# A change to a kernel

A Trainium2 kernel in raw Bass. Each change is traced through the code before it is run; then its result is given, and at the end why.

## The inputs

From the reference program:

~~~python
D_MODEL = 1024
BATCH = 1
SEQ = 512
DEPTH = 1
CHUNK = 64
N_META = 16
D_CONV = D_MODEL // 4
CONV_WIDTH = 31
N_Q_HEADS = 8
N_KV_HEADS = 2
HEAD_DIM = 64
D_ATTN = N_Q_HEADS * HEAD_DIM
D_KV = N_KV_HEADS * HEAD_DIM
WINDOW = 128
N_PREV_CHUNKS = WINDOW // CHUNK - 1
N_HGRN_HEADS = 4
HGRN_DIM = 64
D_HGRN = N_HGRN_HEADS * HGRN_DIM
D_MIX = D_CONV + D_ATTN + D_HGRN
IN_SPLITS = (2 * D_CONV, D_ATTN, D_KV, D_KV, D_HGRN, D_HGRN, D_HGRN, D_HGRN)
D_IN_PROJ = 2 * D_CONV + D_ATTN + 2 * D_KV + 4 * D_HGRN
N_GROUPS = 4
EXPERTS_PER_GROUP = 8
N_EXPERTS = N_GROUPS * EXPERTS_PER_GROUP
TOP_K = 2
D_EXPERT = D_MODEL // 4
EPS = 1e-6
kernel_name = "hymba_chunked_conv_swa_hgrn2_hmoe"
_drawn_inputs = setup_inputs
def setup_inputs(seed: int = 0) -> dict:
    key = jax.random.key(seed)
    ks = jax.random.split(key, 24)
    def n(k, shape, scale):
        return scale * jax.random.normal(k, shape, jnp.float32)
    return {
        "x": n(ks[0], (BATCH, SEQ, D_MODEL), 1.0),
        "meta_tokens": n(ks[1], (N_META, D_MODEL), 1.0),
        "mix_norm": 1.0 + n(ks[2], (DEPTH, D_MODEL), 0.02),
        "w_in": n(ks[3], (DEPTH, D_MODEL, D_IN_PROJ), D_MODEL ** -0.5),
        "conv_dw_w": n(ks[4], (DEPTH, CONV_WIDTH, D_CONV), CONV_WIDTH ** -0.5),
        "conv_dw_b": n(ks[5], (DEPTH, D_CONV), 0.02),
        "conv_ln_g": 1.0 + n(ks[6], (DEPTH, D_CONV), 0.02),
        "conv_ln_b": n(ks[7], (DEPTH, D_CONV), 0.02),
        "attn_sinks": n(ks[8], (DEPTH, N_Q_HEADS), 0.5),
        "hgrn_lb_logits": n(ks[9], (DEPTH, D_HGRN), 0.5),
        "hgrn_norm_g": 1.0 + n(ks[10], (DEPTH, D_HGRN), 0.02),
        "w_out": n(ks[11], (DEPTH, D_MIX, D_MODEL), D_MIX ** -0.5),
        "ffn_norm": 1.0 + n(ks[12], (DEPTH, D_MODEL), 0.02),
        "w_router_group": n(ks[13], (DEPTH, D_MODEL, N_GROUPS), D_MODEL ** -0.5),
        "b_router_group": n(ks[14], (DEPTH, N_GROUPS), 0.01),
        "w_router_expert": n(ks[15], (DEPTH, D_MODEL, N_EXPERTS), D_MODEL ** -0.5),
        "b_router_expert": n(ks[16], (DEPTH, N_EXPERTS), 0.01),
        "w_exp_gate": n(ks[17], (DEPTH, N_EXPERTS, D_MODEL, D_EXPERT), D_MODEL ** -0.5),
        "w_exp_up": n(ks[18], (DEPTH, N_EXPERTS, D_MODEL, D_EXPERT), D_MODEL ** -0.5),
        "w_exp_down": n(ks[19], (DEPTH, N_EXPERTS, D_EXPERT, D_MODEL), D_EXPERT ** -0.5),
        "final_norm": 1.0 + n(ks[20], (D_MODEL,), 0.02),
    }
def setup_inputs(seed=0):
    import zlib
    import numpy as np
    out = dict(_drawn_inputs(seed))
    spreads = {}
    factors = {'conv_ln_g': 9.369,
     'conv_ln_b': 3.949,
     'attn_sinks': 15.319,
     'hgrn_norm_g': 11.845,
     'b_router_group': 11.442,
     'b_router_expert': 12.745,
     'final_norm': 8.67,
     'ffn_norm': 2.673}
    for name, (base, spread) in spreads.items():
        noise = np.random.default_rng([zlib.crc32(name.encode()), seed]).standard_normal(out[name].shape)
        drawn = base * np.exp(spread * noise) if base else spread * noise
        out[name] = __import__('jax').numpy.asarray(drawn.astype(out[name].dtype))
    for name, factor in factors.items():
        out[name] = (out[name] * factor).astype(out[name].dtype)
    return out
~~~

## The kernel

This version passes the check below. Parts that the changes do not touch are left out, as marked.

~~~python
import numpy as np
import concourse.bass as bass
from concourse import mybir
from collections import namedtuple
from contextlib import ExitStack
F32 = mybir.dt.float32
I32 = mybir.dt.int32
U32 = mybir.dt.uint32
ALU = mybir.AluOpType
ACT = mybir.ActivationFunctionType
AX = mybir.AxisListType.X
P = 128
# ... lines 13 to 159 left out
def trunk(nc, x, w_in, attn_sinks, w_out, ffn_norm, w_router_group, b_router_group, w_router_expert,
          b_router_expert, final_norm, w_exp, turned, params, table, normed, expert_out, resid, out):
    ctx = ExitStack()
    with ctx:
# ... lines 164 to 168 left out
        bank = [bank_pair[i // 2][:, i % 2 * 512:(i % 2 + 1) * 512] for i in range(8)]
# ... lines 170 to 228 left out
        sums_in.update(hg=qT[:, 0:3, :].rearrange("p c t -> p (c t)"), q0=w_sums[:, 0:PARTS], q1=w_sums[:, PARTS:])
# ... lines 230 to 280 left out
        a_step = sem("a_step"); v_step = sem("v_step")
# ... lines 282 to 285 left out
        o_done = sem("o_done"); o_taken = sem("o_taken"); osq_done = sem("osq_done"); ms_done = sem("ms_done"); orstd = sem("orstd"); y_h = sem("y_h")
# ... lines 287 to 335 left out
        both = cut(cst, NT * NE).rearrange("p (j n) -> p j n", j=NT)
# ... lines 337 to 433 left out
        def mixer_sync(sp):
# ... lines 435 to 460 left out
            sp.wait_ge(y_h, 2)
# ... lines 462 to 487 left out
        def mixer_scalar(act):
# ... lines 489 to 587 left out
            src = pbank("vm")
            for j in range(1, NT):
                nc.scalar.activation(vp[HD:HD + META, j, :], src[0:META, 0:P], ACT.Copy).then_inc(a_step, 1); an[0] += 1
            nc.scalar.activation(vm[0:META, :], src[0:META, 0:P], ACT.Copy).then_inc(a_step, 1); an[0] += 1
            for ti in range(2):
                s = src[32 * ti + 32:32 * ti + 32 + META, :]
                nc.scalar.activation(v2m[0:META, ti, :], s[:, 0:HD], ACT.Copy).then_inc(a_step, 1); an[0] += 1
                last = nc.scalar.activation(v2m[HD:HD + META, ti, :], s[:, HD:P], ACT.Copy)
                if ti == 0:
                    last.then_inc(a_step, 1); an[0] += 1
                else:
                    last.then_inc(evac, 1)
            first_tile("hg", ACT.Copy)
            def keys_turned(half):
                for ti in range(2):
                    src = bank[5 + ti][half * HD:half * HD + HD, :].rearrange("p (r h e) -> p r h e", r=4, h=2)
                    for hp in range(2):
                        nc.scalar.activation(k2[hp * HD:hp * HD + HD, half::2, ti, :], src[:, :, hp, :], ACT.Copy).then_inc(k2_a, 1)
            act.wait_ge(kbT, 2)
            keys_turned(0)
            first_copy("q0")
            keys_turned(1)
            src = bank[7][0:META, 0:256].rearrange("p (i h e) -> p i h e", i=2, h=2)
            for hp in range(2):
                nc.scalar.activation(k2m[hp * HD:hp * HD + META, :, :], src[:, :, hp, :], ACT.Copy).then_inc(k2_a, 1)
            first_tile("q0", ACT.Copy)
            first_copy("q1")
            first_tile("q1", ACT.Copy)
            act.wait_ge(cen_done, 2)
            nc.scalar.activation(osq, mixT[:, 0:2, :], ACT.Square).then_inc(conv_factor, 1)
            act.wait_ge(conv_means, 2)
            act.wait_ge(lev_w, len(LEVELS))
            step(nc.scalar.activation(ed[0][:, 0, :], bank[7][:, :], ACT.Ln, bias=eps))
            nc.scalar.activation(ed[0][:, 0, :], ed[0][:, 0, :], ACT.Exp, scale=-0.5).then_inc(conv_factor, 1)
            act.wait_ge(cnorm, 2)
            for i in range(2):
                nc.scalar.activation(mixT[:, i, :], mixT[:, i, :], ACT.Silu, scale=cols[:, 72 + i:73 + i],
                                     bias=cols[:, 74 + i:75 + i]).then_inc(y_c, 1)
            act.wait_ge(parts_added, added_count("hg", C21))
            act.wait_ge(first_out, FAST.index("hg"))
            nc.scalar.activation(mixT[:, 6:8, :], mixT[:, 6:8, :], ACT.Silu).then_inc(y_c, 1)
            act.preload_act_table_set("natural_log_exp_and_others")
            def head_squares(ti):
                act.wait_ge(o_taken, ti + 1)
                nc.scalar.activation(qf[:, ti, :], o_sb[:, ti, :], ACT.Square).then_inc(osq_done, 1)
            def head_factor(ti):
                act.wait_ge(ms_done, ti + 1)
                step(nc.scalar.activation(o_factor[:, ti, :], bank[7][:, :], ACT.Ln, bias=eps))
                nc.scalar.activation(o_factor[:, ti, :], o_factor[:, ti, :], ACT.Exp, scale=-0.5).then_inc(orstd, 1)
            def probs(u):
                act.wait_ge(s_ready, u + 1)
                i = u % 3
                for h in range(4):
                    lo = HD if u < 2 else 0
                    nc.scalar.activation(sc[i][:, h, lo:], sc[i][:, h, lo:], ACT.Exp, bias=mx[i][:, h:h + 1],
                                         accum_out=rs[i][:, h:h + 1]).then_inc(a_step, 1); an[0] += 1
                nc.scalar.activation(es[i], es[i], ACT.Exp).then_inc(p_exp, 1)
            def tile_a(u):
                act.wait_ge(pT, u + 1)
                if u >= 1:
                    act.wait_ge(pv, u)
                lo = META if u < 2 else HD + META
                nc.scalar.activation(pa[0:lo, :], bank[5][0:lo, :], ACT.Copy).then_inc(pa_ready, 1)
            def heads_out(u):
                act.wait_ge(pv, u + 1)
                p, g = u // 2, u % 2
                if u == 0:
                    act.wait_ge(cnorm, 2)
                src = bank[4][:, 0:256].rearrange("p (i t) -> p i t", i=2)
                nc.scalar.activation(mixT[:, 2 + 2 * g:4 + 2 * g, p * P:(p + 1) * P], src, ACT.Copy).then_inc(y_a, 1)
            def second_norm(j):
                act.wait_ge(h2_done, 2 * j + 2)
                step(nc.scalar.activation(xf[:, j, :], xr[j], ACT.Square, accum_out=ss[:, j:j + 1]))
                step(nc.scalar.activation(rstd[:, j:j + 1], ss[:, j:j + 1], ACT.Ln, bias=eps, scale=1.0 / D))
                nc.scalar.activation(rstd[:, j:j + 1], rstd[:, j:j + 1], ACT.Exp, scale=-0.5).then_inc(fstat, 1)
            def router_half(j):
                act.wait_ge(xfT, 2 * j + 2)
                src = bank[TURN_BANK[j, 1]][:, :].rearrange("p (k t) -> p k t", k=4)
                nc.scalar.activation(mixT[:, 4:8, j * P:(j + 1) * P], src, ACT.Copy).then_inc(hfT_a, 1)
            U = 2 * NT
# ... lines 668 to 686 stand in the diff
                    second_norm(u // 2 - 2)
            router_half(2)
            second_norm(2)
            second_norm(3)
            def weights():
                act.wait_ge(wdiff, 1)
                nc.scalar.activation(gexp, gexp, ACT.Exp).then_inc(wexp, 1)
                act.wait_ge(wdiff, 2)
                nc.scalar.activation(wd, wd, ACT.Exp).then_inc(wexp, 1)
                act.preload_act_table_set("silu_and_others")
            return weights
        def mixer_vector(dve):
            vn = [0]
            def step(ins):
                vn[0] += 1
                ins.then_inc(v_step, 1)
                dve.wait_ge(v_step, vn[0])
            def mark(ins):
                vn[0] += 1
                ins.then_inc(v_step, 1)
                return vn[0]
            V = nc.vector
            V.memset(warm, 0.0).then_inc(warm_ready, 1)
            mark(V.memset(glu[:, :, 0:TAPS - 1], 0.0))
            mark(V.memset(vp[:, :, :], 0.0))
            def gate_weights(i):
                dve.wait_ge(d_gate[i], 16)
                for k in range(GATE_KS[i].start, GATE_KS[i].stop):
                    w = w_in_sb[:, k, C_GATE:C_GATE + 256]
                    V.tensor_scalar(w, w, cols[:, 62 + k:63 + k], None, ALU.mult).then_inc(gate_w, 1)
            def square_added(k):
                dve.wait_ge(squared, k + 1)
                if k >= 2:
                    dve.wait_ge(sq_added, k - 1)
                V.tensor_tensor(hT[:, 0, :], hT[:, 0, :], hT[:, k, :], ALU.add).then_inc(sq_added, 1)
            def weight_sum(n, i):
                f, c0 = FAST.index(n), FAST_COL[n]
                a11, a21 = (w_in_sb[:, 0:KH, c0 + j * P:c0 + (j + 1) * P] for j in range(2))
                a12, a22 = (w_in_sb[:, KH:KT, c0 + j * P:c0 + (j + 1) * P] for j in range(2))
                s1, s2, s4 = (w_parts[f][:, j] for j in range(3))
                before = 4 * f
                if i == 0:
                    dve.wait_ge(d_win[LOAD_OF["q" if n[0] == "q" else n]], 16)
                    V.tensor_tensor(s1, a21, a22, ALU.add).then_inc(sums_ready, 1)
                elif i == 1:
                    dve.wait_ge(sums_ready, before + 1)
                    V.tensor_tensor(s2, s1, a11, ALU.subtract).then_inc(sums_ready, 1)
                elif i == 2:
                    V.tensor_tensor(a21, a11, a21, ALU.subtract).then_inc(sums_ready, 1)
                else:
                    dve.wait_ge(sums_ready, before + 2)
                    V.tensor_tensor(s4, a12, s2, ALU.subtract).then_inc(sums_ready, 1)
            def weight_sums(n, part=range(4)):
                for i in part:
                    weight_sum(n, i)
            def add_part(n, o):
                if o == U2:
                    dve.wait_ge(first_copied, FAST.index(n) + 1)
                elif o == C22:
                    dve.wait_ge(parts_added, added_count(n, S15))
                elif o == C12:
                    dve.wait_ge(parts_added, added_count(n, U2))
                dve.wait_ge(part_made, part_count(n, (P6, P5, P7, P3, P4)[o]))
                part = part_bank(n, "BCBCB"[o])[:, lead_of(n) if o == C21 else META:EDGE]
                p1 = head_of(n, 1)
                dst = (tail_of(n, 0), tail_of(n, 1), tail_of(n, 1), tail_of(n, 0), p1)[o]
                other = p1[:, META - lead_of(n):] if o in (U2, S15) else dst
                if n[0] == "q":
                    V.scalar_tensor_tensor(out=dst, in0=part, scalar=HD ** -0.5, in1=other, op0=ALU.mult, op1=ALU.add).then_inc(parts_added, 1)
                else:
                    V.tensor_tensor(dst, part, other, ALU.add).then_inc(parts_added, 1)
            tap = [0]
            last = [0, 0]
            def conv(count):
                for t in range(tap[0], tap[0] + count):
                    for i in range(2):
                        src = glu[:, i, META + t:META + t + SEQ]
                        w = cols[:, 2 * t + i:2 * t + i + 1]
                        if t == 0:
                            last[i] = mark(V.tensor_scalar(mixT[:, i, :], src, w, cols[:, 70 + i:71 + i], ALU.mult, ALU.add))
# ... lines 767 to 891 left out
            for c in range(1, NC_):
                u = bank[c // 4][:, (c % 4) * P:(c % 4) * P + P].rearrange("p (i e) -> p i e", i=2)
                for i in range(2):
# ... lines 895 to 899 left out
                    elif c < NC_ - 1:
# ... lines 901 to 903 left out
            def biased(u):
                dve.wait_ge(s_done, u + 1)
                p, g, i = u // 2, u % 2, u % 3
                if u >= 3:
                    dve.wait_ge(pT, u - 2)
                lo = HD if p == 0 else 0
                dist = cst[:, K_DIST + p * DW + lo:K_DIST + (p + 1) * DW]
                for h in range(4):
                    s = bank[2 * (u % 2) + h % 2][:, (h // 2) * DW + lo:(h // 2 + 1) * DW]
                    mark(V.scalar_tensor_tensor(out=sc[i][:, h, lo:], in0=dist, scalar=2.0 ** -(4 * g + h + 1), in1=s,
                                                op0=ALU.mult, op1=ALU.add))
                dve.wait_ge(v_step, vn[0])
                if u < 2:
                    dve.wait_ge(d_sink, 16)
                step(V.tensor_reduce(mx[i], sc[i][:, :, lo:], AX, ALU.max))
                step(V.tensor_tensor(mx[i], mx[i], sink[:, 4 * g:4 * g + 4], ALU.max))
                step(V.tensor_scalar(mx[i], mx[i], -1.0, None, ALU.mult))
                V.tensor_tensor(es[i], mx[i], sink[:, 4 * g:4 * g + 4], ALU.add).then_inc(s_ready, 1)
            def normal(u):
                i = u % 3
                lo = HD if u < 2 else 0
                dve.wait_ge(p_exp, u + 1)
                step(V.tensor_tensor(rs[i], rs[i], es[i], ALU.add))
                step(V.reciprocal(rs[i], rs[i]))
                V.tensor_tensor(sc[i][:, :, lo:], sc[i][:, :, lo:], rs[i].unsqueeze(2).to_broadcast([P, 4, DW - lo]), ALU.mult)\
                    .then_inc(p_ready, 1)
            def tile_b(u):
                dve.wait_ge(pT, u + 1)
                if u >= 1:
                    dve.wait_ge(pv, u)
                V.tensor_copy(pb, bank[6][:, :]).then_inc(pb_ready, 1)
            def hgrn_take(ti):
                dve.wait_ge(o_done, ti + 1)
                V.tensor_copy(o_sb[:, ti, :], bank[7][:, :]).then_inc(o_taken, 1)
            def hgrn_out(ti):
                dve.wait_ge(orstd, ti + 1)
                dve.wait_ge(y_c, 3)
                step(V.tensor_tensor(o_sb[:, ti, :], o_sb[:, ti, :], o_factor[:, ti, :], ALU.mult))
                V.scalar_tensor_tensor(out=mixT[:, 6 + ti, :], in0=o_sb[:, ti, :], scalar=cols[:, 76 + ti:77 + ti],
                                       in1=mixT[:, 6 + ti, :], op0=ALU.mult, op1=ALU.mult).then_inc(y_h, 1)
            add_part("q1", C22)
            for n in range(2 * (nl + 1)):
# ... lines 946 to 966 left out
                if n == SCORES_AT + 1:
                    biased(0)
                if n == 2 * nl:
                    normal(0)
            hgrn_take(0)
            biased(1)
# ... lines 973 to 1000 left out
                for j in js:
                    dve.wait_ge(fstat, j + 1)
                    after(j, V.scalar_tensor_tensor(out=logit[:, j, :], in0=logits_in[:, j * NR:(j + 1) * NR], scalar=rstd[:, j:j + 1],
                                                    in1=rbias[:, :], op0=ALU.mult, op1=ALU.add))
                for j in js:
                    ready(j)
                    after(j, V.tensor_reduce(gm[:, j:j + 1], logit[:, j, 0:NG], AX, ALU.max))
                for j in js:
                    ready(j)
                    after(j, V.scalar_tensor_tensor(out=t4[:, j, :], in0=logit[:, j, 0:NG], scalar=gm[:, j:j + 1], in1=falling[:, 0:NG],
                                                    op0=ALU.is_equal, op1=ALU.mult))
                for j in js:
                    ready(j)
                    after(j, V.tensor_reduce(t_max[:, j:j + 1], t4[:, j, :], AX, ALU.max))
                for j in js:
                    ready(j)
                    after(j, V.tensor_scalar(oh4[:, j, :], t4[:, j, :], t_max[:, j:j + 1], -2 * NEG, ALU.is_equal, ALU.mult))
                for j in js:
                    ready(j)
                    after(j, V.scalar_tensor_tensor(out=groups_of(ev[:, j, :]),
                                                    in0=oh4[:, j, :].unsqueeze(2).to_broadcast([P, NG, EPG]), scalar=NEG,
                                                    in1=groups_of(logit[:, j, NG:]), op0=ALU.add, op1=ALU.min))
                for m, oh in ((m1, oh1), (m2, oh2)):
                    for j in js:
                        ready(j)
                        after(j, V.tensor_reduce(m[:, j:j + 1], ev[:, j, :], AX, ALU.max))
                    for j in js:
                        ready(j)
                        after(j, V.scalar_tensor_tensor(out=t32[:, j, :], in0=ev[:, j, :], scalar=m[:, j:j + 1], in1=falling,
                                                        op0=ALU.is_equal, op1=ALU.mult))
                    for j in js:
                        ready(j)
                        after(j, V.tensor_reduce(t_max[:, j:j + 1], t32[:, j, :], AX, ALU.max))
                    if m is m1:
                        for j in js:
                            ready(j)
                            after(j, V.tensor_scalar(oh[:, j, :], t32[:, j, :], t_max[:, j:j + 1], None, ALU.is_equal))
                        for j in js:
                            ready(j)
                            after(j, V.scalar_tensor_tensor(out=ev[:, j, :], in0=oh[:, j, :], scalar=3 * NEG, in1=ev[:, j, :],
                                                            op0=ALU.mult, op1=ALU.add))
                for j in js:
                    ready(j)
                    V.scalar_tensor_tensor(out=both[:, j, :], in0=t32[:, j, :], scalar=t_max[:, j:j + 1], in1=oh1[:, j, :],
                                           op0=ALU.is_equal, op1=ALU.add).then_inc(picks, 1)
                for j in js:
                    after(j, V.tensor_scalar(oh2[:, j, :], t32[:, j, :], t_max[:, j:j + 1], None, ALU.is_equal))
            def build_codes():
                mark(V.memset(code[:, SLOTS:], float((ROWS_B // 32 << 9) + (4 * LIGHT_COL - AT_LIGHT << 12))))
                for c, ps in enumerate(REST):
                    for n, e in enumerate(ps):
                        mark(V.memset(code[:, e:e + 1], float((ROWS_B // 32 << 9) + (rest_row(c, n) // 32 << 12) + (AT_REST + c << 14) + ROWS_B - ROWS_A)))
                step(V.memset(cap, 32.0))
                mark(V.tensor_copy(code_last[:, SLOTS:], code[:, SLOTS:]))
                mark(V.tensor_scalar(code_last[:, 0:SLOTS], code[:, 0:SLOTS], float(ROWS_A - ROWS_B), None, ALU.add))
            def early_rows():
                dve.wait_ge(ranks, 1)
                step(V.tensor_tensor(early_of, picked[:, :, 0:ET, 0:SLOTS],
                                     rank_early[:, :, 0:SLOTS].unsqueeze(1).to_broadcast([P, 2, ET, SLOTS]), ALU.mult))
                odd = slice(1, SLOTS, 2)
                for k, ins in ((0, mark), (1, step)):
                    ins(V.scalar_tensor_tensor(out=early_of[:, k, :, odd], in0=picked[:, k, 0:ET, odd], scalar=float(ROWS_A - 1),
                                               in1=early_of[:, k, :, odd], op0=ALU.mult, op1=ALU.subtract))
                step(V.tensor_reduce(early_row, early_of, AX, ALU.add))
                by_row = [P, 2 * ET, ROWS_A]
                V.tensor_tensor(early_slot, cst[:, K_IOTA:K_IOTA + ROWS_A].unsqueeze(1).to_broadcast(by_row),
                                early_row.rearrange("p k j -> p (k j)").unsqueeze(2).to_broadcast(by_row), ALU.is_equal).then_inc(match, 1)
            def early_index():
                dve.wait_ge(slots, 1)
                step(V.tensor_scalar(idx_es, bank[2][:, 0:EARLY], float(FAR), None, ALU.add))
                V.tensor_scalar(idx_eg, idx_es, FAR + SEQ - 1, None, ALU.bitwise_and).then_inc(routed, 1)
            def early_known():
                mark(V.tensor_tensor(rank[:, 0:ET, :], rank_early, code.unsqueeze(1).to_broadcast([P, ET, NE]), ALU.add))
                mark(V.tensor_scalar(beyond_early, bank[2][:, EARLY:EARLY + SLOTS], -float(ROWS_A), 0.0, ALU.add, ALU.max))
                mark(V.tensor_scalar(cap[:, 0:SLOTS], bank[2][:, EARLY:EARLY + SLOTS], float(ROWS_B), None, ALU.add))
                step(V.tensor_reduce(placed, picked[:, :, 0:ET, 0:SLOTS], AX, ALU.add))
                step(V.scalar_tensor_tensor(out=placed, in0=early_row, scalar=float(ROWS_A), in1=placed, op0=ALU.is_lt, op1=ALU.mult))
                step(V.scalar_tensor_tensor(out=placed, in0=early_row, scalar=0.0, in1=placed, op0=ALU.is_ge, op1=ALU.mult))
                step(V.scalar_tensor_tensor(out=tok2[:, :, 0:ET], in0=placed, scalar=0.0, in1=tok2[:, :, 0:ET],
                                            op0=ALU.is_equal, op1=ALU.mult))
# ... lines 1081 to 1099 stand in the diff
                    V.tensor_tensor(wr, wr, ffn_gain.unsqueeze(2).to_broadcast([P, KT, NR]), ALU.mult).then_inc(wr_ready, 1)
                    mark(V.tensor_scalar(falling, cst[:, K_IOTA:K_IOTA + NE], -1.0, float(NE), ALU.mult, ALU.add))
                    build_codes()
                if u == U - 1:
                    router_half(0)
                if u >= 5 and u % 2 == 1:
                    normed_rows((u - 5) // 2)
            residual(5)
            router_half(1)
            router_half(2)
            for k in range(2):
                mark(V.tensor_scalar(tok2[:, k], cst[:, K_TOK:K_TOK + NT], float(k * SEQ - FAR), None, ALU.add))
            normed_rows(2)
            select(range(ET), bank[0], ET)
            dve.wait_ge(picks, ET)
            dve.wait_ge(v_step, vn[0])
            step(V.tensor_tensor(sum3, both[:, 0, :], both[:, 1, :], ALU.add))
            mark(V.tensor_tensor(early_val, picked[:, :, 0:ET, 0:SLOTS],
                                 tok2[:, :, 0:ET].unsqueeze(3).to_broadcast([P, 2, ET, SLOTS]), ALU.mult))
            step(V.tensor_tensor(sum3, sum3, both[:, 2, :], ALU.add))
            mark(V.memset(sum3_late[:, 0:SLOTS], 0.0))
            mark(V.tensor_copy(sum3_late[:, SLOTS:], sum3[:, SLOTS:]))
            residual(6)
            early_rows()
            router_half(3)
            early_index()
            early_known()
            residual(7)
            router_half(3, 1)
            select([NT - 1], bank[6], NT)
            dve.wait_ge(v_step, vn[0])
            V.tensor_tensor(gexp, logit[:, :, 0:NG], gm.unsqueeze(2).to_broadcast([P, NT, NG]), ALU.subtract).then_inc(wdiff, 1)
            V.tensor_tensor(wd, m2, m1, ALU.subtract).then_inc(wdiff, 1)
            normed_rows(3)
            mark(V.memset(first[:, 0:1], 0.0))
            mark(V.memset(quarter[:, 0:SLOTS], 0.0))
            mark(V.memset(quarter[:, SLOTS:RING], 1.0))
            mark(V.memset(packed[:, 0:SLOTS], 0.0))
            mark(V.memset(packed[:, SLOTS:RING], float(8 * (4 * (MID_COL - LIGHT_COL) + AT_LIGHT) + 1)))
            def sort_in():
                count, rank_last, count_col = bank[7][:, 0:NE], bank[7][:, NE:2 * NE], bank[7][0:NE, 2 * NE:2 * NE + 1]
                fixed = slice(0, SLOTS)
                dve.wait_ge(counts, 1)
                mark(V.scalar_tensor_tensor(out=key_col[0:NE, :], in0=count_col, scalar=float(NE), in1=cst[0:NE, K_KEYC:K_KEYC + 1],
                                            op0=ALU.mult, op1=ALU.add))
                mark(V.scalar_tensor_tensor(out=key, in0=count, scalar=float(NE), in1=cst[:, K_KEY:K_KEY + NE],
                                            op0=ALU.mult, op1=ALU.add))
                first_rest = slice(0, len(REST[0]))
                mark(V.scalar_tensor_tensor(out=rest_rank, in0=rank_last[:, first_rest], scalar=1.0, in1=both[:, ET, first_rest],
                                            op0=ALU.add, op1=ALU.mult))
                mark(V.scalar_tensor_tensor(out=late_by, in0=rank_last[:, fixed], scalar=float(ROWS_B), in1=beyond_early,
                                            op0=ALU.is_ge, op1=ALU.mult))
                mark(V.tensor_tensor(short, count, cap, ALU.subtract))
                step(V.tensor_tensor(rank[:, ET, :], rank_last, code_last, ALU.add))
                V.tensor_scalar(above[0:NE, :], key[0:NE, :], key_col[0:NE, :], None, ALU.is_lt).then_inc(order_in, 1)
                step(V.scalar_tensor_tensor(out=rest_rank[:, FROM_END], in0=both[:, ET, FROM_END], scalar=float(ROWS_B + 1),
                                            in1=rest_rank[:, FROM_END], op0=ALU.mult, op1=ALU.subtract))
                by_rest = [P, len(REST[0]), ROWS_B]
                V.tensor_tensor(rest_is.rearrange("p (e r) -> p e r", e=len(REST[0])),
                                cst[:, K_IOTA + 1:K_IOTA + 1 + ROWS_B].unsqueeze(1).to_broadcast(by_rest),
                                rest_rank.unsqueeze(2).to_broadcast(by_rest), ALU.is_equal).then_inc(rest_in, 1)
                mark(V.tensor_tensor(rank[:, ET, fixed], rank[:, ET, fixed], late_by, ALU.add))
                mark(V.scalar_tensor_tensor(out=short[:, fixed], in0=short[:, fixed], scalar=0.0, in1=beyond_early,
                                            op0=ALU.max, op1=ALU.add))
            def order():
                o = slice(RING, NE)
                p_in = bank[7][:, o]
                dve.wait_ge(ordered, 1)
                mark(V.tensor_scalar(quarter[:, o], p_in, float(AT_MID), 2.0, ALU.is_lt, ALU.mult))
                mark(V.tensor_scalar(t_l[:, o], p_in, -float(MID_LESS), 0.0, ALU.add, ALU.min))
                step(V.tensor_copy(pos_col[0:NE, :], bank[7][0:NE, NCOL:NCOL + 1]))
                mark(V.scalar_tensor_tensor(out=t_h[:, o], in0=p_in, scalar=-float(HEAVY_LESS), in1=quarter[:, o], op0=ALU.add, op1=ALU.mult))
                mark(V.scalar_tensor_tensor(out=quarter[:, o], in0=p_in, scalar=float(AT_LIGHT), in1=quarter[:, o], op0=ALU.is_lt, op1=ALU.add))
                step(V.tensor_tensor(packed[:, o], p_in, t_l[:, o], ALU.add))
                V.tensor_scalar(here[0:NE, :], cst[0:NE, K_IOTA:K_IOTA + NE], pos_col[0:NE, :], None, ALU.is_equal).then_inc(order_in, 1)
            def experts():
                dve.wait_ge(ordered, 2)
                V.tensor_copy(tab[0:1, 1 + MORE:1 + MORE + NE], bank[7][0:1, 0:NE]).then_inc(tables, 1)
            def words():
                o = slice(RING, NE)
# ... lines 1180 to 1265 left out
        def mixer_tensor(pe):
# ... lines 1267 to 1295 left out
            def fast_part(n, o):
# ... lines 1297 to 1304 left out
                elif o == P6:
# ... lines 1306 to 1308 left out
                elif o == P5:
# ... lines 1310 to 1312 left out
                elif o == P2:
                    pe.wait_ge(first_copied, f + 1)
                    w, h, out_b = w_hi[:, :, one], h_hi[:, :, first:EDGE], acc[0][:, first:EDGE]
                elif o == P7:
# ... lines 1317 to 1319 left out
                elif o == P3:
# ... lines 1321 to 1400 left out
            def scores(u):
                p, g, i = u // 2, u % 2, u % 2
                if u >= 2:
                    pe.wait_ge(s_ready, u - 1)
                lo = 0 if p else HD
                k0 = p * KW + lo - HD
                for pair in range(2):
                    for h in range(2):
                        s = slice(h * HD, h * HD + HD)
                        ins = T.matmul(bank[2 * i + h][:, pair * DW + lo:(pair + 1) * DW], qT[s, 2 * g + pair, p * P:(p + 1) * P],
                                       keys[g][s, k0:k0 + DW - lo], start=True, stop=True)
                ins.then_inc(s_done, 1)
            def hgrn_output(ti):
                if ti == 0:
                    pe.wait_ge(conv_factor, 2)
                    pe.wait_ge(g_used, 2 * nl + 1)
                else:
                    pe.wait_ge(orstd, ti)
                for c in range(NC_):
                    t = slice(c * CHUNK, (c + 1) * CHUNK)
                    halves = [slice(hp * HD, hp * HD + HD) for hp in range(2)]
                    for s in halves:
                        T.matmul(bank[7][s, t], v2[s, c, ti, :], A[s, ti, t], start=True, stop=False)
                    for s in halves:
                        ins = T.matmul(bank[7][s, t], state[s, c, ti, :], qb[s, ti, t], start=False, stop=True)
                ins.then_inc(o_done, 1)
            nl = len(LEVELS)
            pe.wait_ge(kf_steps, 2)
            pe.wait_ge(parts_added, added_count("q0", C21))
            for n in range(2 * (nl + 1)):
                ti, l = n % 2, (nl - n // 2)
                if l < nl:
                    pe.wait_ge(lev_w, l + 1)
                if n >= 2:
                    pe.wait_ge(g_used, n - 1)
                for c in range(NC_):
                    for hp in range(2):
                        s = slice(hp * HD, hp * HD + HD)
                        t = slice(c * CHUNK, (c + 1) * CHUNK)
                        if l == nl:
                            kk, qq = kf[s, ti, META + c * CHUNK:META + (c + 1) * CHUNK], qf[s, ti, t]
                        else:
                            kk = qq = lev[l][s, ti, t]
                        ins = T.matmul(bank[2 + n % 2][s, t], kk, qq, start=True, stop=True)
                ins.then_inc(g_done, 1)
                if n == MEANS_AT:
                    conv_sums()
                if n == SQUARES_AT:
                    conv_squares()
                if n == SCORES_AT:
                    pe.wait_ge(state_done, 1)
                    scores(0)
                if n == LAST_PART_AT:
                    fast_part("q1", 6)
            def hgrn_means(ti):
                pe.wait_ge(osq_done, ti + 1)
                T.matmul(bank[7][:, :], cst[:, K_HEAD:K_HEAD + P], qf[:, ti, :], start=True, stop=True).then_inc(ms_done, 1)
            def turn(u):
                pe.wait_ge(p_ready, u + 1)
                i = u % 3
                if u >= 1:
                    pe.wait_ge(pa_ready, u)
                    pe.wait_ge(pb_ready, u)
                lo = HD if u < 2 else 0
                for h in range(4):
                    T.transpose(bank[5][0:HD + META - lo, h * P:(h + 1) * P], sc[i][:, h, lo:HD + META], ident)
                    ins = T.transpose(bank[6][:, h * P:(h + 1) * P], sc[i][:, h, HD + META:], ident)
                ins.then_inc(pT, 1)
            def values(u):
                p, g = u // 2, u % 2
                pe.wait_ge(pa_ready, u + 1)
                pe.wait_ge(pb_ready, u + 1)
                if u >= 1:
                    pe.wait_ge(y_a, u)
                e = slice(g * HD, g * HD + HD)
                pa_of, pb_of = (a.rearrange("p (r h t) -> p h r t", r=2, h=2) for a in (pa, pb))
                outs = [bank[4][h * HD:h * HD + HD, 0:2 * P].rearrange("p (r t) -> p r t", r=2) for h in range(2)]
                for h, o in enumerate(outs):
                    if p == 0:
                        T.matmul(o, vm[0:META, e], pa_of[0:META, h], start=True, stop=False)
                    else:
                        T.matmul(o, vp[0:HD + META, p, e], pa_of[0:HD + META, h], start=True, stop=False)
                for h, o in enumerate(outs):
                    ins = T.matmul(o, va[:, p, e], pb_of[:, h], start=False, stop=True)
                ins.then_inc(pv, 1)
            def project(i, ks=range(KT)):
# ... lines 1487 to 1493 stand in the diff
                    pe.wait_ge(d_wout[n], 16)
# ... lines 1495 to 1500 stand in the diff
                    ins.then_inc(oproj, 1)
            def router_turn(j, n):
                pe.wait_ge(h2_done, 2 * j + n + 1)
                for k in range(4):
                    ins = T.transpose(bank[TURN_BANK[j, n]][:, k * P:(k + 1) * P], xr[j][:, (4 * n + k) * P:(4 * n + k + 1) * P], ident)
                ins.then_inc(xfT, 1)
            def router(j, out_b, ks):
                if j == 0:
                    pe.wait_ge(wr_ready, 1)
                for k in ks:
                    src = h_low[:, k, :] if j == NT - 1 and k < 4 else mixT[:, k, j * P:(j + 1) * P]
                    ins = T.matmul(out_b[:, j * NR:(j + 1) * NR], src, wr[:, k, :], start=(k == 0), stop=(k == KT - 1))
                return ins
            hgrn_output(0)
            pe.wait_ge(g_used, 2 * (nl + 1))
            pe.wait_ge(first_out, FAST.index("q1"))
            pe.wait_ge(parts_added, added_count("q1", C21))
# ... lines 1518 to 1527 stand in the diff
                if u >= U - 2:
                    j = u - U + 2
                    pe.wait_ge(s_ready, u + 1)
# ... lines 1531 to 1538 stand in the diff
                router(j, bank[0], range(KT)).then_inc(logits, 1)
            def early_ranks():
                pe.wait_ge(picks, ET)
                o = bank[1]
                T.matmul(o[:, 0:3 * NE], tri, both[:, 0:3, :], start=True, stop=False)
                T.matmul(o[:, NE:3 * NE], ones, both[:, 0:2, :], start=False, stop=False)
                T.matmul(o[:, 2 * NE:3 * NE], ones, both[:, 0, :], start=False, stop=True).then_inc(ranks, 1)
            def early_lists():
                pe.wait_ge(match, 1)
                vals = early_val.rearrange("p k j n -> p (k j) n")
                for i in range(2 * ET):
                    for n in range(2):
                        T.matmul(bank[2][n * ROWS_A:(n + 1) * ROWS_A, 0:EARLY], early_slot[:, i, :], vals[:, i, n::2],
                                 start=(i == 0), stop=(i == 2 * ET - 1))
                T.matmul(bank[2][:, EARLY:EARLY + SLOTS], ones, sum3[:, 0:SLOTS], start=True, stop=True).then_inc(slots, 1)
            tri, ones = cst[:, K_TRI:K_TRI + P], cst[:, K_ONE:K_ONE + P]
            router_of(0)
            router_turn(2, 0)
            router_turn(2, 1)
            router_of(1)
            router_of(2)
            project(6)
            early_ranks()
            router_turn(3, 0)
            project(7, range(3))
            early_lists()
            project(7, range(3, KT))
            pe.wait_ge(hfT_v, 4)
            router(3, bank[6], range(4))
            router_turn(3, 1)
            fill(bank[4], 1)
            pe.wait_ge(hfT_v, 5)
            router(3, bank[6], range(4, KT)).then_inc(logits, 1)
            pe.wait_ge(d_xg[0], 16)
            turn_x(T, xg[0]).then_inc(xT_made, 1)
        def mixer_gpsimd(pool):
            Q = nc.gpsimd
            Q.dma_start(sink[:, :], attn_sinks.to_broadcast([P, NQ])).then_inc(d_sink, 16)
            pool.wait_ge(product, 1)
            Q.dma_start(rbias[:, 0:NG], b_router_group[0:1, :].to_broadcast([P, NG])).then_inc(d_rt, 16)
            Q.dma_start(rbias[:, NG:], b_router_expert[0:1, :].to_broadcast([P, NE])).then_inc(d_rt, 16)
            Q.dma_start(gain, ffn_norm[0:1, :].to_broadcast([P, D])).then_inc(d_gain, 16)
            pool.wait_ge(g_used, 2 * (len(LEVELS) + 1))
            Q.dma_start(wr[:, :, 0:NG], w_router_group[0].rearrange("(k p) n -> p k n", p=P)).then_inc(d_rt, 16)
            Q.dma_start(wr[:, :, NG:], w_router_expert[0].rearrange("(k p) n -> p k n", p=P)).then_inc(d_rt, 16)
            for j in range(ET):
                pool.wait_ge(xf_ready, j + 1)
                Q.dma_start(normed[j * P:(j + 1) * P, :], xf[:, j, :]).then_inc(d_norm, 16)
        NB = len(BLOCKS)
        MIX_BANK = ((2, 3), (1, 6), (7, 0), (4, 5))
        WHOLE = 2
        total = bank_pair[2][:, :]
        weight_of = area_x[:, 0:2 * P].rearrange("p (k n) -> p k n", k=2)
        ROOM_FROM = max(LAST_OF[RING - 1::RING]) + 1
        SUMS = 2 * ET
        def turn_x(T, src):
            cols_of = src.rearrange("p (d k) -> p k d", k=KT)
            for k in range(KT):
                ins = T.transpose(bank[2 + k // 4][:, (k % 4) * P:(k % 4 + 1) * P], cols_of[:, k, :], ident)
            return ins
        def gate_up(T, out_b, x, slot, ks):
            for k in ks:
                for h in range(2):
                    ins = T.matmul(out_b[h * BC:(h + 1) * BC, 0:2 * P], x[:, k, :],
                                   w_gate_up[slot][:, :, k, h * P:(h + 1) * P], start=(k == 0), stop=(k == KT - 1))
            return ins
        def gate_up_small(T, out_b, x, slot, ks):
            for k in ks:
                for q in range(4):
                    ins = T.matmul(out_b[q * 32:(q + 1) * 32, 0:P], x[:, k, :],
                                   w_gate_up[slot][:, q // 2, k, q % 2 * P:(q % 2 + 1) * P], start=(k == 0), stop=(k == KT - 1),
                                   tile_position=(0, q * 32))
            return ins
        def turn_act(T):
            return T.transpose(bank[4][:, 0:P], ab, ident)
        def turn_act_small(T):
            return T.transpose(bank[4][:, 0:BC], ab[BC:P, :], ident[BC:P, BC:P])
        def down(T, out_b, slot):
            for f in range(2):
                for n in range(2):
# ... lines 1619 to 2204 left out
~~~

## The check

Each version is built for the chip and then run in the instruction-level simulator with its race detector on. The run must end, and the outputs must be finite and agree with the reference within bounds. A version can fail by a data race, a semaphore race, a deadlock, NaN or inf, wrong values, a read of memory that it has not written, or a refusal by the build. The simulator fills memory that was never written with NaN and refuses most reads of bytes that still belong to an earlier tile.

## Change 1, to the kernel above

~~~diff
--- before.py
+++ after.py
@@ -668,19 +668,21 @@
             probs(0)
             head_squares(0)
             for u in range(U):
-                if u == 0:
-                    tile_a(0)
+                if u < 3:
+                    tile_a(u)
                 if u + 1 < U:
                     probs(u + 1)
-                if u > 0:
+                if u >= 3:
                     tile_a(u)
+                if u == 0:
+                    head_factor(0)
                 if u == 1:
                     head_squares(1)
                 if u == U - 1:
                     router_half(1)
                 heads_out(u)
-                if u < 2:
-                    head_factor(u)
+                if u == 1:
+                    head_factor(1)
                 if u == U - 2:
                     router_half(0)
                 if u >= 4 and u % 2 == 0:
@@ -1081,19 +1083,26 @@
             rank_early = bank[1][:, 0:ET * NE].rearrange("p (j n) -> p j n", j=ET)
             U = 2 * NT
             for u in range(U):
-                if u >= 1:
+                if u == 0:
+                    tile_b(0)
+                    normal(1)
+                    biased(2)
+                elif u == 1:
+                    tile_b(1)
+                    hgrn_take(1)
+                elif u == 2:
+                    normal(2)
+                    hgrn_out(0)
+                    biased(3)
+                    hgrn_out(1)
+                    tile_b(2)
+                else:
                     normal(u)
-                if 1 <= u <= 2:
-                    hgrn_out(u - 1)
-                if u < 3:
-                    tile_b(u)
-                else:
                     residual(u - 3)
-                if u == 1:
-                    hgrn_take(1)
-                if u + 2 < U:
-                    biased(u + 2)
-                if u >= 3:
+                    if u == 3:
+                        biased(4)
+                    if u + 2 < U:
+                        biased(u + 2)
                     tile_b(u)
                 if u == 3:
                     dve.wait_ge(d_rt, 64)
@@ -1487,7 +1496,7 @@
                 j, n = i // 2, i % 2
                 if i == 0:
                     pe.wait_ge(y_c, 2)
-                    pe.wait_ge(y_h, 2)
+                    pe.wait_ge(orstd, 2)
                 if n == 0:
                     pe.wait_ge(y_a, 2 * j + 2)
                 if j == 0:
@@ -1495,6 +1504,8 @@
                 if i >= 1:
                     pe.wait_ge(h2_done, i)
                 for k in ks:
+                    if i == 0 and k == 6:
+                        pe.wait_ge(y_h, 2)
                     ins = T.matmul(bank[7][:, :], mixT[:, k, j * P:(j + 1) * P], w_out_sb[:, n, k, :],
                                    start=(k == 0), stop=(k == KT - 1))
                 if k == KT - 1:
@@ -1518,10 +1529,13 @@
             scores(1)
             U = 2 * NT
             for u in range(U):
-                if u + 2 < U:
+                if u == 0 or 3 <= u < U - 2:
                     scores(u + 2)
                 turn(u)
-                if u == 1:
+                if u == 0:
+                    hgrn_means(0)
+                    scores(3)
+                elif u == 1:
                     hgrn_output(1)
                 elif u >= 2:
                     project(u - 2)
@@ -1531,8 +1545,9 @@
                     router_turn(j, 0)
                     router_turn(j, 1)
                 values(u)
-                if u < 2:
-                    hgrn_means(u)
+                if u == 1:
+                    scores(4)
+                    hgrn_means(1)
             def router_of(j):
                 pe.wait_ge(hfT_a, j + 1)
                 pe.wait_ge(hfT_v, j + 1)
~~~

### Trace

1. The hunks, in order.
 - ACT loop: `tile_a(u)` goes before `probs(u + 1)` for u < 3. `head_factor(0)` goes before `heads_out(0)`; `head_factor(1)` stays after `heads_out(1)`. Banks 5, 7 and 4; `pT`, `pv`, `ms_done`, `orstd`.
 - DVE loop: u = 0, 1, 2 are spelled out and later trips take the `else`. It touches `sc`, `pb`, `o_sb`, `mixT[:, 6:8]`; `p_ready`, `s_ready`, `pb_ready`, `o_taken`, `y_h`.
 - `project`, two hunks: the i = 0 wait on `y_h` 2 becomes `orstd` 2, and `y_h` 2 is waited at k = 6. Bank 7.
 - PE loop, two hunks: `scores(3)`, `scores(4)`, `hgrn_means(0)` move. Banks 0 to 3 and 7.

2. Is each call made exactly once? SEQ 512 over tiles of 128 gives NT = 4, so U = 8.
 - PE: scores 0 and 1 come before the loop, 2 and 3 at u = 0, 4 at u = 1, and `3 <= u < U - 2` gives 5, 6, 7 at u = 3, 4, 5. The order is 0..7, so the `s_done` counts keep their meaning.
 - DVE: biased 0 and 1 come before, 2 at u = 0, 3 at u = 2, 4 and 5 at u = 3, 6 at u = 4, 7 at u = 5. normal 0 comes before, 1 at u = 0, 2 at u = 2, then u. tile_b is 0..7 in order. residual 0..4 runs at u = 3..7, and 5 follows the loop as printed.
 - ACT: tile_a, probs, heads_out, head_squares and head_factor each run once, in order.

3. Does any trip deadlock? Trip 0:
 - PE `scores(2)` needs `s_ready` 1 (biased 0). `turn(0)` needs `p_ready` 1 (normal 0, before the loop) and gives `pT` 1.
 - `hgrn_means(0)` needs `osq_done` 1; ACT issues `head_squares(0)` before its loop, and that needs `o_taken` 1 from `hgrn_take(0)`, which precedes `biased(1)` on DVE.
 - `scores(3)` needs `s_ready` 2: `biased(1)`, fed by `scores(1)`, which PE issued before its loop.
 - ACT runs `tile_a(0)`, then `probs(1)` (`s_ready` 2, gives `p_exp` 2), then `head_factor(0)` (`ms_done` 1, gives `orstd` 1).
 - DVE runs `tile_b(0)`, `normal(1)` (`p_exp` 2), `biased(2)` (`s_done` 3). `values(0)` has `pa_ready` 1 and `pb_ready` 1. `heads_out(0)` follows on `pv` 1. Everything is met.

4. Trip 1.
 - PE `turn(1)`: `p_ready` 2, `pa_ready` 1, `pb_ready` 1. `hgrn_output(1)`: `orstd` 1, gives `o_done` 2.
 - DVE `tile_b(1)`: `pT` 2, `pv` 1; `hgrn_take(1)`: `o_done` 2, gives `o_taken` 2.
 - ACT `tile_a(1)`, `probs(2)` (`s_ready` 3 from `biased(2)`), `head_squares(1)` (`o_taken` 2), `heads_out(1)` (`pv` 2).
 - PE `values(1)` needs `pa_ready` 2, `pb_ready` 2, `y_a` 1; `scores(4)` needs `s_ready` 3; `hgrn_means(1)` needs `osq_done` 2. ACT `head_factor(1)` then gives `orstd` 2. No cycle.

5. Trip 2.
 - DVE `normal(2)` needs `p_exp` 3, given by `probs(2)`. `hgrn_out(0)` needs `orstd` 1 and `y_c` 3. `biased(3)` needs `s_done` 4 and `pT` 1. `hgrn_out(1)` needs `orstd` 2.
 - PE `turn(2)` has `p_ready` 3; `project(0)` has `orstd` 2, `y_a` 2 and, at k = 6, `y_h` 2. None of the DVE calls up to `hgrn_out(1)` needs `project(0)`.
 - DVE `tile_b(2)` needs `pT` 3 and `pv` 2; ACT `tile_a(2)` needs the same. `values(2)` then gets its `pa_ready` 3 and `pb_ready` 3.

6. Trips 3 and onward.
 - ACT `probs(3)`, at u = 2, has `s_ready` 4, so `normal(3)` gets `p_exp` 4.
 - `residual(0)` is taken to wait on projection 0, which step 5 finishes; its body is left out.
 - `biased(4)` needs `s_done` 5 and `pT` 2; `biased(5)` needs `s_done` 6 and `pT` 3. PE `scores(5)` needs only `s_ready` 4, given by `biased(3)`.
 - ACT `probs(4)` needs `s_ready` 5 (biased 4), then `tile_a(3)`. `tile_b(3)` comes after `biased(5)`, which does not depend on `values(3)`.
 - From u = 4 all three queues have the earlier order: `scores(6)` needs `s_ready` 5, `biased(6)` needs `s_done` 7 and `pT` 4. At u = 7 no score or biased remains.

7. Is a score bank overwritten while DVE reads it? The Trainium skill says two engines on one bank and quadrant at once raise a collision, with no arbitration. `scores(3)` writes banks 2 and 3, last read by `biased(1)`: `s_ready` 2. `scores(4)` writes 0 and 1, last read by `biased(2)`: `s_ready` 3. The increment sits on the last DVE op of biased, behind `dve.wait_ge(v_step, vn[0])`, which covers the bank reads. Because `pe.wait_ge(s_ready, u - 1)` travels with the call, the `qT` and key columns are guarded by the same counts as before.

8. Bank 7 over its new life. `hgrn_output(0)` → `hgrn_take(0)` → `head_squares(0)` → `hgrn_means(0)` (`osq_done` 1) → Ln read → `orstd` 1 → `hgrn_output(1)` (waits `orstd` 1) → `hgrn_take(1)` → `head_squares(1)` → `hgrn_means(1)` → Ln read → `orstd` 2 → `project(0)`. `head_factor` steps on the Ln before the Exp that increments `orstd`, so that read of bank 7 is complete. The replacement of `y_h` 2 by `orstd` 2 therefore still protects the bank.

9. Are the matmul operands of `project(0)` ready early? k = 0, 1 are covered by `y_c` 2. k = 2..5 are attention outputs covered by `y_a` 2. k = 6, 7 are written by `hgrn_out` and covered by the new `pe.wait_ge(y_h, 2)` at k == 6; k = 7 follows it on the same queue. `project(0)` uses the default full `ks`, so k == 6 is met. An open accumulation group in bank 7 while PE stalls is harmless: PE issues nothing else between, and `start=(k == 0)` is unique.

10. Reuse of `sc`, `mx`, `es`, `rs` (three slots). `biased(3)` writes slot 0 after `pT` 1; `biased(4)` slot 1 after `pT` 2; `biased(5)` slot 2 after `pT` 3. Each `pT` follows `p_ready` and hence `p_exp`, so ACT and DVE readers are past. `normal(2)` now precedes `biased(3)` on a different slot. `probs(3)` writes `rs[0]` after `s_ready` 4, long after `normal(0)`.

11. Reuse of `pa`, `pb`, banks 4, 5, 6: the waits on `pv`, `pa_ready`, `pb_ready` and `y_a` live inside the helpers and move with them. `tile_a(2)` before `probs(3)` keeps its `pv` 2.

12. Does `o_factor` or `o_sb` meet a new overlap? Their allocation is left out. `o_factor[:, 0]` may now be written before `values(0)` ends, but the operands of `values(0)` (`vm`, `va`, `pa`, `pb`) are used again by `values(1)`, which already overlapped its life. It now lives past `normal(2)`, as `o_factor[:, 1]` did before. `hgrn_out(0)` sees `hgrn_take(0)` through `orstd`.

13. The sync queue's `sp.wait_ge(y_h, 2)` releases transfers that are left out. Do earlier uses still precede it? Before: `normal(2)`, `biased(3)`, `hgrn_take(1)`, `tile_b(1)` on DVE, and `values(1)`, `hgrn_means(1)` on PE. The same set precedes it now, so the release is no weaker. `d_wout` still gates the weights.

14. Weighing: counts agree on every trip, each moved read keeps its wait, and no operand form is new. The riskiest new access is `project(0)` writing bank 7 before `y_h` 2; `pe.wait_ge(orstd, 2)` closes it, with the k == 6 wait for `mixT[:, 6:8]`. What remains is aliasing in unprinted allocations. The forecast is a pass.

Verdict before the run: it passes the check (chance of passing: 88 in 100).

### Result

The version passed the check. It also gave the right result on a Trainium2 chip.

## Why change 1 passed

A near version failed with a data race:

~~~text
PsumBankConflict: PSUM bank conflict (core 0): Activation READ(bank_pair3) and the earlier PE WRITE(bank_pair3) both use PSUM bank 7, partitions 0-31, and nothing orders them: the earlier instruction is PE instruction #701 and engine Activation is only synchronized with PE instructions through #689.
Prior Instruction I-3675 :  PE Matmult out=[dt.float32@bank_pair3_set+512:[[1024, 128], [1, 512]]] in=[dt.float32@area_w_set+1536:[[18432, 128], [1, 512]], dt.float32@area_m_set+1536:[[4096, 128], [1, 128]]] start_tensor_calc=False stop_tensor_calc=False tile_size=(128, 128) tile_position=(0, 0) 
[cut]
~~~

From that version to this one:

~~~diff
--- before.py
+++ after.py
@@ -1497,4 +1497,5 @@
                 if i == 0:
                     pe.wait_ge(y_c, 2)
+                    pe.wait_ge(orstd, 2)
                 if n == 0:
                     pe.wait_ge(y_a, 2 * j + 2)
~~~

The change lets output projection 0 start before the gated HGRN outputs are finished. Its old gate, `pe.wait_ge(y_h, 2)`, also kept bank 7 safe: `hgrn_out(1)` waits for `orstd` 2, and ACT raises that only after its `Ln` read of `bank[7]` in `head_factor(1)`. With the wait moved to `k == 6`, the matmuls for k = 0 to 5 would have lost that order.

The replacement `pe.wait_ge(orstd, 2)` restores it. `mixT[:, 6:8]` keeps its own guard at k = 6, and k = 7 follows on the same queue.

The near version differs by this one line, and its run gave a conflict: "Activation READ(bank_pair3)" against an earlier PE write in PSUM bank 7, unordered. The operand offsets, 1536 in both inputs, equal 3 × 512, which is k = 3 of projection 0, and both start and stop flags are False. PE #689 fits `hgrn_means(1)`, followed by the eight transposes of `turn(2)` and k = 0 to 3, which ends at #701. The read is likely the `Ln` of `head_factor(1)`; the message does not name it.

The rule that two engines may not use one bank and quadrant at once comes from the message and from the Trainium skill's PSUM page, which says the hardware does not arbitrate. The near version on a chip: not run.

The trace in hindsight. The forecast was right. Step 8 decided it by following bank 7 to `orstd` 2; step 9 closed the operands.

Step 7 is false in "the `qT` and key columns are guarded by the same counts": `s_ready` counts `biased` calls and guards the score banks. For the in-loop scores, the late part of `qT` is covered by `pe.wait_ge(parts_added, added_count("q1", C21))`, ahead of the loop.

Step 12 is false in "`values(1)`, which already overlapped its life": before the change `hgrn_out(0)` preceded `tile_b(1)`, and `values(1)` waits for that call's `pb_ready` 2, so the life of `o_factor[:, 0]` had ended.

Steps 6, 12 and 13 rested on left-out lines (`residual`, the allocations, the sync queue), and step 8 on the unprinted ACT `step`. The pass found no fault in the aliasing.

To carry over. When a wait that gates a whole matmul group is moved to a later k, list everything it ordered by implication, and check that another wait still orders the last read of the output PSUM bank before the group's first write.
